# A change to a kernel

A Trainium2 kernel in raw Bass. Each change is traced through the code before it is run; then its result is given, and at the end why.

## The inputs

From the reference program:

~~~python
D_MODEL = 1024
BATCH = 1
SEQ = 256
DEPTH = 2
MIX_WIDTH = D_MODEL
HEAD_DIM = 64
ATTN_WIDTH = D_MODEL // 2
N_Q_HEADS = ATTN_WIDTH // HEAD_DIM
N_KV_HEADS = N_Q_HEADS // 4
KV_WIDTH = N_KV_HEADS * HEAD_DIM
WINDOW = 128
BLOCK = 128
ROPE_THETA = 500000.0
ROPE_DIM = HEAD_DIM // 4
CONV_WIDTH = D_MODEL // 4
CONV_K = 3
POOL_WIDTH = D_MODEL // 4
POOL_WINDOWS = (2, 4, 8, 16)
POOL_GROUP = POOL_WIDTH // len(POOL_WINDOWS)
IN_WIDTH = ATTN_WIDTH + 2 * KV_WIDTH + 3 * CONV_WIDTH + POOL_WIDTH
IN_SPLITS = (ATTN_WIDTH,
             ATTN_WIDTH + KV_WIDTH,
             ATTN_WIDTH + 2 * KV_WIDTH,
             ATTN_WIDTH + 2 * KV_WIDTH + CONV_WIDTH,
             ATTN_WIDTH + 2 * KV_WIDTH + 2 * CONV_WIDTH,
             ATTN_WIDTH + 2 * KV_WIDTH + 3 * CONV_WIDTH)
PEER_HEADS = 8
PEER_NKEYS = 128
PEER_EXPERTS = PEER_NKEYS * PEER_NKEYS
PEER_QDIM = 256
PEER_TOPK = 16
PEER_CHUNK = 128
EPS = 1e-6
MASK_VALUE = -1e30
DEPTH_2 = 1
MIX_WIDTH_2 = D_MODEL
def setup_inputs(seed=0):
    out = dict(first_inputs(seed))
    for name, value in second_inputs(seed + 1).items():
        if name != "x":
            out[name + "_2"] = value
    return out
def setup_inputs(seed=0):
    import zlib
    import numpy as np
    out = dict(_drawn_inputs(seed))
    spreads = {}
    factors = {'norm1_g': 3.465,
     'norm2_g': 3.67,
     'q_norm_g': 8.0,
     'k_norm_g': 8.0,
     'attn_sink': 8.0,
     'mix_norm_w_2': 2.824,
     's5_lambda_re_2': 64.0,
     's5_lambda_im_2': 37.752,
     's5_log_dt_2': 38.032,
     's5_b_re_2': 52.384,
     's5_b_im_2': 52.056,
     's5_c_re_2': 54.224,
     's5_c_im_2': 52.008,
     'ssd_conv_b_2': 6.32,
     'ssd_d_2': 168.807,
     'ssd_norm_w_2': 4.289,
     'xa_norm_w_2': 8.0,
     'mem_norm_w_2': 8.0,
     'ffn_norm_w_2': 4.759,
     'ffn_conv_b_2': 33.946,
     'final_norm_w_2': 21.977}
    for name, (base, spread) in spreads.items():
        noise = np.random.default_rng([zlib.crc32(name.encode()), seed]).standard_normal(out[name].shape)
        drawn = base * np.exp(spread * noise) if base else spread * noise
        out[name] = __import__('jax').numpy.asarray(drawn.astype(out[name].dtype))
    for name, factor in factors.items():
        out[name] = (out[name] * factor).astype(out[name].dtype)
    return out
~~~

## The kernel

This version passes the check below. Parts that the changes do not touch are left out, as marked.

~~~python
import math
from contextlib import ExitStack
import concourse.bass as bass
from concourse import mybir
ALU = mybir.AluOpType
ACT = mybir.ActivationFunctionType
F32 = mybir.dt.float32
F32R = mybir.dt.float32r
I32 = mybir.dt.int32
U32 = mybir.dt.uint32
AX_X = mybir.AxisListType.X
P = 128
T = 256
TT = T // P
D = 1024
KD = D // P
# ... lines 17 to 20 left out
HIGHS = 4
# ... lines 22 to 26 left out
U_WQ, N_WQ = 72, 16
# ... lines 28 to 37 left out
AHEAD = 22
AHEAD_PICK = 11
# ... lines 40 to 60 left out
PRE = 3
def expert_unit(i):
    if i < 2 * AHEAD:
        return i if i < 2 else 2 * i - 2 - i % 2
    if i < 4 * AHEAD - 2:
        return 4 * ((i - 2 * AHEAD) // 2) + 4 + i % 2
    return i
def layer_stream(layer):
    first = layer * PER_LAYER
    units, place = [], {}
    for name, u, n in (("in", U_IN, N_IN), ("out", U_OUT, N_OUT), ("wq", U_WQ, N_WQ)):
# ... lines 72 to 78 left out
    after = (layer + 1) * PER_LAYER
    rest = [(after + U_ADA + i, i) for i in range(N_ADA)] + [(after + U_ADB + i, 16 + i) for i in range(N_ADB - HOISTED)]
    return own + rest if layer + 1 < DEPTH else own
PLACES = [layer_stream(layer) for layer in range(DEPTH)]
# ... lines 83 to 85 left out
STARTS = [sum(len(units) for units, _ in PLACES[:n]) for n in range(DEPTH + 1)]
# ... lines 87 to 90 left out
    def mark(self, ins, name):
        self.n[name] = self.n.get(name, 0) + 1
        ins.then_inc(self.sems(name), 1)
# ... lines 94 to 96 left out
    def wait(self, name, value):
        self.eng.wait_ge(self.sems(name), value)
def program(nc, wstream, consts, mixconst, crow, xT, memT, pos, vec2, s5b, s5c, wglu, wdt, out):
    ctx = ExitStack()
    with ctx:
# ... lines 102 to 114 left out
        HOT = nc.alloc_sbuf_tensor_at("one_hots", [P, HIGHS, D], F32, offset=-(-nc.sbuf_base // 32) * 32)
        RING_HI = sb("ring_hi", [P, HIGHS, D], F32R)
# ... lines 117 to 119 left out
        CST = sb("consts_sb", [P, C_COLS])
# ... lines 121 to 124 left out
        RS = sb("rstd", [P, 3, T])
# ... lines 126 to 128 left out
        J = sb("routes", [P, 3, T])
        PS = ctx.enter_context(nc.psum_tensor("banks", [P, 8, 512], F32))
        SPILL = nc.dram_tensor("spill", (DEPTH, AHEAD, P, 512), F32, kind="Internal").ap()
        CROW_KEPT = nc.dram_tensor("c_row_kept", (P, D), F32, kind="Internal").ap()
        RAW = [RS[:, 0:2, :].rearrange("p a t -> p (a t)"), PK[:, 0:512], J[:, 0:2, :].rearrange("p a t -> p (a t)")]
# ... lines 134 to 138 left out
        def S(name):
            if name not in named:
                named[name] = pools[0][len(named)]
            return named[name]
# ... lines 143 to 156 left out
        iota = CST[:, C_IOTA:C_IOTA + P]
# ... lines 158 to 189 left out
        class Tiles:
            def __init__(self):
                self.n = 0
            def bank(self, pe):
                return self.bank_after(pe, "bank_emptied")
# ... lines 195 to 214 left out
        def parts_of(u):
            return RING_HI[:, u % HIGHS, :], RING_LO[:, u % SLOTS, :]
# ... lines 217 to 246 left out
        def split_high(act, u, fresh):
            arrived(act.eng, u)
            if not fresh:
                act.eng.wait_ge(units_used, u - HIGHS + 1)
            act.mark(act.eng.activation(RING_HI[:, u % HIGHS, :], RING[:, u % SLOTS, :], ACT.Copy), "high")
        def split_low(v, u, n):
            v.wait("high", n + 1)
            v.mark(v.eng.tensor_tensor(RING_LO[:, u % SLOTS, :], RING[:, u % SLOTS, :],
                                       RING_HI[:, u % HIGHS, :].bitcast(F32), ALU.subtract), "split")
        def operand_high(act, hi, full, n, ready, name):
            for k in range(n):
                act.wait(ready, k + 1)
                act.mark(act.eng.activation(hi[:, k, :], full[:, k, :], ACT.Copy), name)
        def operand_low(v, lo, full, hi, n, name, done):
            for k in range(n):
                v.wait(name, k + 1)
                v.mark(v.eng.tensor_tensor(lo[:, k, :], full[:, k, :], hi[:, k, :].bitcast(F32), ALU.subtract), done)
# ... lines 264 to 276 left out
        def norm_inverse(v, width, name, bank=1):
            v.wait(name + "_sum", 1)
            v(nc.vector.tensor_scalar(RS[:, 0, :], PS[:, bank, 0:T], 1.0 / width, EPS, ALU.mult, ALU.add),
              name + "_var")
            v(nc.vector.reciprocal(RS[:, 1, :], RS[:, 0, :]), name + "_inverse")
        def norm_root(act, name):
            act.wait(name + "_inverse", 1)
            act(nc.scalar.activation(RS[:, 2, :], RS[:, 1, :], ACT.Sqrt), name + "_rstd")
        def norm_apply(v, dst, src, gain, shift, name):
            v.wait(name + "_rstd", 1)
            v(nc.vector.tensor_tensor(dst, src, RS[:, 2:3, :].to_broadcast([P, KD, T]), ALU.mult),
# ... lines 288 to 312 left out
        def spread_rstd(pe):
            pe.wait_ge(S("x_rstd"), 1)
            for tt in range(TT):
                mm = pe.matmul(PS[:, 0, tt * P:(tt + 1) * P], RT[:, 2 + tt:3 + tt].to_broadcast([P, P]), ident,
# ... lines 317 to 321 left out
        def flow_low(v, dst, shift, k):
            v.wait("h_high", k + 1)
            if shift is None:
                i = nc.vector.tensor_tensor(H_LO[:, k, :], dst[:, k, :], H_HI[:, k, :].bitcast(F32), ALU.subtract)
            else:
                i = nc.vector.scalar_tensor_tensor(H_LO[:, k, :], dst[:, k, :], col(shift, k),
                                                   H_HI[:, k, :].bitcast(F32), ALU.add, ALU.subtract)
# ... lines 329 to 336 left out
        def high_flow(act, src, shift):
            for k in range(KD):
                act.wait("h_scaled", k + 1)
                if shift is None:
                    i = nc.scalar.activation(H_HI[:, k, :], src[:, k, :], ACT.Copy)
# ... lines 342 to 373 left out
        with nc.Block() as block:
# ... lines 375 to 406 left out
            def _(sc):
# ... lines 408 to 419 left out
                for u in range(PRE):
                    split_high(act, u, True)
# ... lines 422 to 461 left out
        for layer in range(DEPTH):
            S_IN, S_OUT, S_WQ, S_EXP = (STARTS[layer] + PLACES[layer][1][n] for n in ("in", "out", "wq", "exp"))
            S_END = S_EXP + N_EXP
# ... lines 465 to 486 left out
            with nc.Block() as block:
# ... lines 488 to 661 left out
                def _(sc):
                    act = Steps(sc, S)
                    high_flow(act, H, MOD[:, 0:8])
                    def next_high(i):
                        split_high(act, S_IN + i, False)
                    def drain(i):
                        sc.wait_ge(units_used, used(S_IN + i))
                        src = PS[:, 2 + i % 3, 0:T]
                        if i < VALUES:
                            gain = L_KG if i == 0 else L_QG
                            act.mark(sc.activation(QSQ[:, i, :], src, ACT.Square), "qk_squares")
                            act.mark(sc.activation(Z[:, i, :], src, ACT.Copy, scale=LV[:, gain:gain + 1]), "z_copied")
                        elif i in (POOLED, POOLED + 1):
                            act.mark(sc.activation(PU[:, i - POOLED, 8:8 + T], src, ACT.Copy), "z_copied")
                        else:
                            act.mark(sc.activation(Z[:, i, :], src, ACT.Copy), "z_copied")
# ... lines 678 to 687 left out
                    def probs_copy(hh):
                        act.wait("probs_turned", hh + 1)
                        act.mark(sc.activation(PT[:, hh, :, :].rearrange("p a b -> p (a b)"), PS[:, 6 + hh % 2, :],
                                               ACT.Copy), "probs_taken")
                    def attended_high(j):
                        act.wait("attended", j + 1)
                        act.mark(sc.activation(MIX_HI[:, j, :], PS[:, j % 2, 0:T], ACT.Copy), "mix_high")
                    split_high(act, S_IN + PRE, True)
# ... lines 696 to 714 left out
                    act.mark(sc.activation(VP[:, :, 0, 0:64], vt[:, :, 0, :], ACT.Copy), "v_padded")
                    act.mark(sc.activation(VP[:, :, 1, 64:128], vt[:, :, 1, :], ACT.Copy), "v_padded")
# ... lines 717 to 728 left out
                    split_high(act, S_OUT, False)
# ... lines 730 to 735 left out
                    split_high(act, S_OUT + 1, False)
# ... lines 737 to 739 left out
                    split_high(act, S_OUT + 2, False)
# ... lines 741 to 744 left out
                    for i in range(2):
                        act.mark(sc.activation(MIX_HI[:, 6 + i, :], PS[:, 5, i * T:(i + 1) * T], ACT.Copy,
                                               scale=LV[:, L_PSC + i:L_PSC + i + 1]), "pool_high")
                    for i in range(2):
                        act.wait("conv_mixed", i + 1)
                        act.mark(sc.activation(MIX_HI[:, 4 + i, :], MIX[:, 4 + i, :], ACT.Copy), "conv_high")
                    attended_high(3)
                    split_high(act, S_OUT + 3, False)
                    for i in range(N_OUT):
                        if i + HIGHS < N_OUT + PRE:
                            split_high(act, S_OUT + i + HIGHS, False)
# ... lines 756 to 759 left out
                def _(dve):
# ... lines 761 to 784 left out
                    def maxes(j):
# ... lines 786 to 790 left out
                        v.mark(dve.tensor_tensor(ESK[:, o], LV[:, s], MX[:, o], ALU.subtract), "maxes")
                    def probabilities(j):
# ... lines 793 to 797 left out
                        v.mark(dve.tensor_tensor(SC[:, o, :], SC[:, o, :], SUM[:, o].unsqueeze(2).to_broadcast([P, 4, T]),
                                                 ALU.mult), "probs")
                    def attended_low(j):
                        v.wait("mix_high", j + 1)
                        v.mark(dve.tensor_tensor(MIX_LO[:, j, :], PS[:, j % 2, 0:T], MIX_HI[:, j, :].bitcast(F32),
                                                 ALU.subtract), "mix_low")
# ... lines 804 to 811 left out
                    v.mark(dve.tensor_copy(KEY_ROWS.rearrange("p t (h d) -> p t h d", h=2),
                                           QI[:, 16:20].rearrange("p (h t) -> p t h", t=2).unsqueeze(3)
                                           .to_broadcast([P, 2, 2, 64])), "key_rstd")
# ... lines 815 to 858 left out
                    v.mark(dve.tensor_tensor(PL, PL, PU[:, :, 8:8 + T], ALU.subtract), "pooled")
# ... lines 860 to 879 left out
                    for i in range(2):
                        v.mark(dve.scalar_tensor_tensor(MIX_LO[:, 6 + i, :], PS[:, 5, i * T:(i + 1) * T],
                                                        LV[:, L_PSC + i:L_PSC + i + 1], MIX_HI[:, 6 + i, :].bitcast(F32),
                                                        ALU.mult, ALU.subtract), "pool_low")
# ... lines 884 to 886 left out
                    for i in range(2):
                        v.wait("conv_high", i + 1)
                        v.mark(dve.tensor_tensor(MIX_LO[:, 4 + i, :], MIX[:, 4 + i, :], MIX_HI[:, 4 + i, :].bitcast(F32),
                                                 ALU.subtract), "conv_low")
# ... lines 891 to 899 left out
                                                        X[:, i, :], ALU.mult, ALU.add), "x_mixed")
                        if i + HIGHS < N_OUT + PRE:
                            split_low(v, S_OUT + i + HIGHS, N_IN + i + HIGHS - PRE)
                        modulation(12 + 3 * i // 2, 12 + 3 * (i + 1) // 2)
                    if layer == 0:
                        v.wait("modulated", N_LATE)
                        v(dve.tensor_tensor(MOD[:, 24:40], MOD[:, 24:40], LV[:, L_BADA + 24:L_BADA + 40], ALU.add), "mod")
                        v(dve.tensor_scalar(S1G[:, 8:16], MOD[:, 32:40], 1.0, None, ALU.add), "mod")
                        v(dve.tensor_tensor(S1G[:, 8:16], S1G[:, 8:16], LV[:, L_N2:L_N2 + 8], ALU.mult), "mod")
                    token_inverse(v)
                    v.wait("x_mixed", N_OUT)
                    v.wait("rstd_spread", 1)
            end_of_block()
            a = Arena()
            Q = a(16, T)
            KS = a(32, P)
            V16 = a(32, 16)
            I16 = a(32, 16, dt=U32)
            I16F = a(32, 16)
            CAND = a(16, 16, 16)
            TOP = a(16, 16)
            POS, PA, PB = a(16, 16, dt=U32), a(16, 16, dt=U32), a(16, 16, dt=U32)
            AF, BF = a(T), a(T)
            OH = a(T, 16)
            SEL = a(2, T)
            GT = a(16, 16)
            GS = a(16)
# ... lines 927 to 939 stand in the diff
                    stream(sp, S_WQ + SLOTS, S_EXP)
                    def spill(p):
                        sp.wait_ge(S("ahead_gelu"), p + 1)
                        sp.dma_start(SPILL[layer, p], STAGE[:, p % 2, :]).then_inc(spilled[p % 2], 16)
                    for i in range(2 * AHEAD + SLOTS):
                        stream(sp, S_EXP + i, S_EXP + i + 1)
                        if i >= SLOTS + 3 and i % 2:
                            spill((i - SLOTS - 3) // 2)
                        if i == 2 * AHEAD:
                            for p in range(2):
                                sp.wait_ge(spilled[p], kept + 16)
                                if p == 1:
                                    sp.wait_ge(S("keys_copied"), 8)
                                sp.dma_start(RAW[p], SPILL[layer, p]).then_inc(S(f"reloaded{p}"), 16)
                    spill(AHEAD - 1)
                    for p in range(2):
                        sp.wait_ge(S(f"reloaded{p}"), 16)
                @block.tensor
                def _(pe):
                    tiles = Tiles()
                    tiles.n = PRE
                    def keys(h):
                        pe.wait_ge(S("q_copied"), 2 * h + 2)
                        if h >= 2:
                            pe.wait_ge(S("keys_copied"), h - 1)
                        for m in range(4):
                            tt, half = m // 2, m % 2
# ... lines 967 to 970 left out
                    for h in range(1, 8):
                        for i in range(PRE if h == 1 else 2 * h, 2 * h + 2):
                            b = tiles.bank_after(pe, "q_copied")
# ... lines 974 to 976 left out
                    keys(7)
                    tiles.n = 0
                    def ahead():
                        for p in range(AHEAD):
                            if p >= 2:
                                pe.wait_ge(S("ahead_gelu"), p - 1)
                            for e in range(2):
                                u = S_EXP + 2 * p + e
                                arrived(pe, u)
                                if p + e == 0:
                                    pe.wait_ge(S("h_whole"), KD)
                                for k in range(KD):
                                    mm = pe.matmul(PS[:, 6 + p % 2, e * T:(e + 1) * T],
                                                   RING[:, u % SLOTS, k * P:(k + 1) * P], H32[:, k, :],
                                                   start=(k == 0), stop=(k == KD - 1))
                                    if k == KD - 1:
                                        mm.then_inc(units_used, 1)
                                    yield
                    first = ahead()
                    for _ in range(2 * KD * AHEAD_PICK):
                        next(first)
                    for i in range(3):
                        pe.wait_ge(S("by_tile"), i + 1)
                        b = tiles.bank(pe)
                        for tt in range(TT):
                            mm = pe.transpose(PS[:, b, tt * P:(tt + 1) * P], PICK[:, i, tt * P:(tt + 1) * P], ident)
# ... lines 1003 to 1016 stand in the diff
                        pass
                @block.scalar
                def _(sc):
                    act = Steps(sc, S)
                    high_flow(act, H32, MOD[:, 24:32])
                    split_high(act, S_WQ + PRE, True)
                    for k in range(KD):
                        act.wait("h_low", k + 1)
                        act.mark(sc.activation(H32[:, k, :], H32[:, k, :], ACT.Identity, bias=col(MOD[:, 24:32], k)),
                                 "h_whole")
                    nxt = Drain(sc)
                    def keys(h):
                        act.wait("key_scored", h + 1)
                        act.mark(sc.activation(KS[:, 4 * h:4 * h + 4, :].rearrange("p a b -> p (a b)"),
                                               PS[:, h % 2, :], ACT.Copy), "keys_copied")
                    for i in range(N_WQ):
                        sc.wait_ge(units_used, used(S_WQ + i))
                        act.mark(sc.activation(Q[:, i, :], PS[:, nxt(), 0:T], ACT.Copy), "q_copied")
                        if i + HIGHS < N_WQ:
                            split_high(act, S_WQ + i + HIGHS, False)
                        if i % 2 and i >= 3:
                            keys(i // 2 - 1)
                    keys(7)
                    nxt.n = 0
                    def ahead_gelu(p):
                        sc.wait_ge(units_used, used(S_EXP + 2 * p + 1))
                        if p >= 2:
                            sc.wait_ge(spilled[p % 2], kept + 16 * (p // 2))
                        act.mark(sc.activation(STAGE[:, p % 2, :], PS[:, 6 + p % 2, :], ACT.Gelu), "ahead_gelu")
                    def by_tile(i, src):
                        act.wait("routed", i + 1)
                        act.mark(sc.activation(PICK[:, i, :].rearrange("p (t h k) -> p h t k", h=8, t=TT),
                                               src.rearrange("p (h t k) -> p h t k", h=8, t=TT), ACT.Copy),
                                 "by_tile")
                    for p in range(6):
                        ahead_gelu(p)
                    act.wait("centred", 1)
                    act(sc.activation(GT, GT, ACT.Exp), "gate_exp")
                    for p in range(6, 9):
                        ahead_gelu(p)
                    by_tile(0, SEL[:, 0, :])
                    for p in range(9, AHEAD_PICK):
                        ahead_gelu(p)
                    by_tile(1, SEL[:, 1, :])
# ... lines 1061 to 1077 stand in the diff
                    act.wait("g_copied", GROUPS)
# ... lines 1079 to 1089 stand in the diff
                    norm_flow(v, H32, S1G[:, 8:16], MOD[:, 24:32])
                    split_low(v, S_WQ + PRE, 0)
                    def top16(rows, src, val, idx):
                        for half in range(2):
                            o = slice(8 * half, 8 * half + 8)
                            for r in rows:
                                v.mark(dve.max(val[:, r, o], src(r)), "top")
                            v.wait("top", v.n["top"])
                            for r in rows:
                                v.mark(dve.max_index(idx[:, r, o], val[:, r, o], src(r)), "top")
                            if half == 0:
                                for r in rows:
                                    v.mark(dve.match_replace(src(r), val[:, r, o], src(r), -3e38), "top")
                            v.wait("top", v.n["top"])
                    for h in range(8):
                        for i in (2 * h, 2 * h + 1):
                            if i + HIGHS < N_WQ:
                                split_low(v, S_WQ + i + HIGHS, i + HIGHS - PRE)
                        if h >= 1:
                            v.wait("keys_copied", h)
                            top16(range(4 * h - 4, 4 * h), lambda r: KS[:, r, :], V16, I16)
                    v.wait("keys_copied", 8)
                    top16(range(28, 32), lambda r: KS[:, r, :], V16, I16)
                    v(dve.tensor_copy(I16F, I16), "pick")
                    pair = V16.rearrange("p (g h) k -> p g h k", h=2)
                    v(dve.tensor_tensor(CAND, pair[:, :, 0, :].unsqueeze(3).to_broadcast([P, 16, 16, 16]),
                                        pair[:, :, 1, :].unsqueeze(2).to_broadcast([P, 16, 16, 16]), ALU.add), "pick")
                    flat = CAND.rearrange("p g i j -> p g (i j)")
                    top16(range(16), lambda r: flat[:, r, :], TOP, POS)
                    v(dve.tensor_tensor(GT, TOP, TOP[:, :, 0:1].to_broadcast([P, 16, 16]), ALU.subtract), "centred")
                    v(dve.tensor_scalar(PA, POS, 4, None, ALU.logical_shift_right), "pick")
                    v(dve.tensor_scalar(PB, POS, 15, None, ALU.bitwise_and), "pick")
                    ipair = I16F.rearrange("p (g h) k -> p g h k", h=2)
                    for n, (pi, pf) in enumerate(((PA, AF), (PB, BF))):
                        v(dve.tensor_copy(pf, pi.rearrange("p a b -> p (a b)")), "pick")
                        v(dve.tensor_tensor(OH, pf.unsqueeze(2).to_broadcast([P, T, 16]),
                                            iota16.unsqueeze(1).to_broadcast([P, T, 16]), ALU.is_equal), "pick")
                        oh4 = OH.rearrange("p (g k) j -> p g k j", g=16)
                        v(dve.tensor_tensor(oh4, oh4, ipair[:, :, n, :].unsqueeze(2).to_broadcast([P, 16, 16, 16]),
                                            ALU.mult), "pick")
                        v(dve.tensor_reduce(SEL[:, n, :], OH, AX_X, ALU.add), "routed")
                    v.wait("gate_exp", 1)
# ... lines 1132 to 1145 stand in the diff
                    v.wait("split", highs + PRE)
            end_of_block()
            with nc.Block() as block:
                E, E_LO, E_HI = WK[:, :, 0:512], WK_LO[:, :, 0:512], WK_LO[:, :, 512:1024]
                CROWX = AR[:, 0:D]
                ADAX = [AR[:, D * (b + 1):D * (b + 2)] for b in range(4)]
                Y = AR[:, P * T - 2 * D:P * T].rearrange("p (a d) -> p a d", a=TT)
                hoisted = hoisted_units(layer)
                @block.sync
                def _(sp):
                    def reload(p):
                        if p >= 3:
                            sp.wait_ge(S("weighted"), p - 2)
                        sp.wait_ge(spilled[p % 2], kept + 16 * (p // 2 + 1))
                        sp.dma_start(RAW[p % 3], SPILL[layer, p]).then_inc(S(f"reloaded{p % 3}"), 16)
                    reload(2)
                    def hoist(k):
                        if k == 0:
                            sp.wait_ge(S("weighted"), 10)
                            sp.dma_start(CROWX, CROW_KEPT).then_inc(S("c_row"), 16)
                        if 0 <= k < len(hoisted):
                            if k >= 4:
                                sp.wait_ge(S("hoisted"), k - 3)
                            sp.dma_start(ADAX[k % 4], wstream[hoisted[k][0]]).then_inc(S(f"ada{k % 4}"), 16)
                    k = 0
                    for i in range(V0 + SLOTS, N_EXP + SLOTS):
                        stream(sp, S_EXP + i, S_EXP + i + 1)
                        if i < 4 * AHEAD + 2:
                            if i > V0 + SLOTS and i % 2:
                                reload((i - V0 - SLOTS - 1) // 2 + 3)
                                if i > V0 + SLOTS + 20:
# ... lines 1177 to 1186 left out
                def _(pe):
                    def made_before(pe, i, r):
                        if i >= V0 + PRE or i < V0:
                            pe.wait_ge(S("split"), r * SLOTS + (i + 1 - V0 - PRE))
                    def first_product(i, r, bank):
                        for e in range(2):
                            made_before(pe, i + e, r)
                            unit_product(pe, PS[:, bank, e * T:(e + 1) * T], S_EXP + i + e, H_HI, H_LO)\
                                .then_inc(units_used, 1)
                    def second_product(i, r, s, j, first=False, last=False):
                        pe.wait_ge(S("gated"), j + 1)
                        for e in range(2):
                            made_before(pe, i + e, r)
                            o = slice(e * T, (e + 1) * T)
                            unit_wide(pe, S_EXP + i + e, E_HI[:, s, o], E_LO[:, s, o], first and e == 0,
                                      last and e == 1, "y_bank" if last and e == 1 else None)\
                                .then_inc(units_used, 1)
                    def step(r, q, gelu=True):
                        j = r * 2 + q
                        if gelu:
                            pe.wait_ge(S("gelu_done"), j - AHEAD)
                        first_product(2 + 4 * q, r, 1 - q)
                        second_product(4 + 4 * q, r, q, j)
                    for p in range(AHEAD - 1):
                        second_product(V0 + 2 * p, 0, p % 2, p, first=(p == 0))
                    step(AHEAD // 2 - 1, 1, False)
                    step(AHEAD // 2, 0, False)
                    step(AHEAD // 2, 1)
                    with pe.Fori(AHEAD // 2 + 1, 31) as r:
# ... lines 1216 to 1232 left out
                def _(sc):
                    def high(i, r):
                        u = S_EXP + i
                        sc.wait_ge(loaded[u % SLOTS], 16 * (u // SLOTS + 1) + 16 * r)
                        sc.wait_ge(units_used, r * SLOTS + (u - HIGHS + 1))
                        sc.activation(RING_HI[:, u % HIGHS, :], RING[:, u % SLOTS, :], ACT.Copy)\
                            .then_inc(S("high"), 1)
                    def e_high(j, s):
                        sc.wait_ge(S("weighted"), j + 1)
                        sc.activation(E_HI[:, s, :], E[:, s, :], ACT.Copy).then_inc(S("e_high"), 1)
                    def step(r, q):
                        j, i = r * 2 + q, 4 * q
                        high(2 + i, r)
                        sc.wait_ge(units_used, r * SLOTS + (S_EXP + i))
# ... lines 1247 to 1251 left out
                    for p in range(AHEAD - 1):
                        if p == PRE // 2:
                            for q in range(2):
                                sc.wait_ge(spilled[q], kept + 16 * (AHEAD // 2))
                        if 2 * p >= PRE:
                            high(V0 + 2 * p, 0)
                        if 2 * p + 1 >= PRE:
                            high(V0 + 2 * p + 1, 0)
                        e_high(p, p % 2)
                    high(4 * AHEAD - 2, 0)
                    high(4 * AHEAD - 1, 0)
                    high(4 * AHEAD, 0)
                    e_high(AHEAD - 1, 1)
                    high(4 * AHEAD + 1, 0)
                    with sc.Fori(AHEAD // 2, 31) as r:
# ... lines 1267 to 1270 left out
                    sc.wait_ge(units_used, S_EXP + 252)
# ... lines 1272 to 1279 left out
                    for n in range(2):
                        for tt in range(TT):
# ... lines 1282 to 1285 left out
                            act.mark(sc.activation(Y[:, tt, n * 512:(n + 1) * 512], PS[:, 4 + 2 * tt + n, :], ACT.Copy),
# ... lines 1287 to 1294 left out
                def _(dve):
                    def low(i, r):
                        u = S_EXP + i
                        dve.wait_ge(S("high"), r * SLOTS + (i + 1 - V0 - PRE))
                        dve.tensor_tensor(RING_LO[:, u % SLOTS, :], RING[:, u % SLOTS, :],
                                          RING_HI[:, u % HIGHS, :].bitcast(F32), ALU.subtract).then_inc(S("split"), 1)
                    def weight_ahead(p):
                        if p >= 2:
                            dve.wait_ge(S(f"reloaded{p % 3}"), 16 * (p // 3 + p % 3 // 2))
                        if p >= 2:
                            dve.wait_ge(units_used, used(S_EXP + V0 + 2 * (p - 2) + 1))
# ... lines 1306 to 1308 left out
                    def weight(j, s):
                        dve.wait_ge(S("gelu_done"), j + 1 - AHEAD)
# ... lines 1311 to 1313 left out
                    def rest(j, s):
                        dve.wait_ge(S("e_high"), j + 1)
                        dve.tensor_tensor(E_LO[:, s, :], E[:, s, :], E_HI[:, s, :].bitcast(F32), ALU.subtract)\
                            .then_inc(S("gated"), 1)
# ... lines 1318 to 1335 left out
                    for p in range(AHEAD - 1):
                        if p:
                            if 2 * p >= PRE:
                                low(V0 + 2 * p, 0)
                            low(V0 + 2 * p + 1, 0)
# ... lines 1341 to 1343 left out
                    low(4 * AHEAD - 2, 0)
                    weight_ahead(AHEAD - 1)
                    low(4 * AHEAD - 1, 0)
                    low(4 * AHEAD, 0)
                    rest(AHEAD - 1, 1)
                    low(4 * AHEAD + 1, 0)
                    modulate(AHEAD - 1)
                    for r in range(AHEAD // 2, 31):
# ... lines 1352 to 1418 left out
        with nc.Block() as block:
# ... lines 1420 to 1427 left out
            def _(pe):
# ... lines 1429 to 1469 left out
                def rows(n):
# ... lines 1471 to 1477 left out
                    for m in range(4):
                        h = 4 * (n % 3) + m
                        mm = pe.matmul(PS[:, 5 - 5 * (n % 2), m * P:(m + 1) * P],
                                       DA[:, c, h:h + 1].to_broadcast([P, P]), tri, start=True, stop=True)
# ... lines 1482 to 1541 left out
                pe.wait_ge(S("bank_emptied"), tiles.n)
# ... lines 1543 to 1567 left out
            def _(sc):
# ... lines 1569 to 1576 left out
                def drain(i):
                    sc.wait_ge(units_used, used(I_IN + i))
                    src = PS[:, 2 + i % 3, 0:T]
                    if i < FIRST_C:
                        act.mark(sc.activation(ZU[:, i, :], src, ACT.Copy), "drained")
                    elif i < FIRST_Z:
                        c = CHANNELS[i - FIRST_C]
                        sc.activation(XP[:, c, 3:3 + T], src, ACT.Copy)
                        act.mark(sc.activation(XC[:, c, :], src, ACT.Copy, scale=V2[:, W_CW + 42 + c:W_CW + 43 + c]),
                                 "drained")
                    else:
                        act.mark(sc.activation(ZU[:, i - FIRST_Z + 2, :], src, ACT.Silu), "drained")
                        if i >= N_IN2 - HIGHS:
                            split_high(act, I_OUT + i - (N_IN2 - HIGHS), True)
                def fold(j0, j1):
                    for j in range(j0, j1):
                        sc.activation(CRF[:, j, :], SCM[:, 0, j, :], ACT.Copy, scale=C8[11][:, j:j + 1])
                        act.mark(sc.activation(CRI[:, j, :], SCM[:, 0, j, :], ACT.Copy, scale=C8[12][:, j:j + 1]),
# ... lines 1595 to 1598 left out
                act(sc.activation(TAB[:, :, 2, :], TAB[:, :, 0, :], ACT.Copy, scale=-1.0), "table_negated")
# ... lines 1600 to 1641 left out
                act(sc.activation(RS[:, 2, :], RS[:, 1, :], ACT.Sqrt), "ssd_rstd")
                act.wait("bank_emptied", at["ssd_y"])
                for f in range(2):
                    act.wait("glu", f + 1)
                    act.mark(sc.activation(MIX[:, f, :], PS[:, 2 + (at["ssd_y"] + f) % 4, 0:T], ACT.Sigmoid),
                             "bank_emptied")
                act.wait("mixed", 8)
                act(sc.activation(MIX_HI2[:, 0:2, :], MIX[:, 0:2, :], ACT.Copy), "mix_high")
                act(sc.activation(RT[:, 0:1], EPS_COL, ACT.Sqrt), "root_table")
                for i in range(8):
                    if i + HIGHS < 8 + PRE:
                        split_high(act, I_OUT + i + HIGHS, False)
# ... lines 1654 to 1656 left out
            def _(dve):
# ... lines 1658 to 1674 left out
                for k in range(8):
                    r = 2 ** k
                    src = TAB[:, :, 0:2, 0:r]
                    ck = RED2[:, k, :].unsqueeze(2).unsqueeze(3).to_broadcast([P, 8, 2, r])
                    sk = RED[:, k, :].unsqueeze(2).unsqueeze(3).to_broadcast([P, 8, 2, r])
                    v.mark(dve.tensor_tensor(CKU[:, :, :, 0:r], src, ck, ALU.mult), "s5")
                    v(dve.tensor_tensor(SKU[:, :, :, 0:r], src, sk, ALU.mult), "s5")
                    v.mark(dve.tensor_tensor(TAB[:, :, 0, r:2 * r], CKU[:, :, 0, 0:r], SKU[:, :, 1, 0:r], ALU.subtract),
# ... lines 1683 to 1700 left out
                tt_(fim, fim, t0, ALU.subtract)
# ... lines 1702 to 1705 left out
                def fold(j0, j1):
                    for j in range(j0, j1):
# ... lines 1708 to 1710 left out
                        v(dve.scalar_tensor_tensor(SCM[:, 1, j, :], SCM[:, 1, j, :], nfre[:, j:j + 1], CRI[:, j, :],
                                                   ALU.mult, ALU.subtract), "s5")
                v.wait("dt_raw", 1)
                raw = S1.rearrange("p (a b) -> p a b", a=2)
                v(dve.tensor_tensor(raw, PS[:, 5, 0:24].rearrange("p (a b) -> p a b", a=2),
                                    V2[:, W_DTB:W_DTB + 12].unsqueeze(1).to_broadcast([P, 2, 12]), ALU.add),
# ... lines 1717 to 1735 left out
                v(dve.tensor_tensor(DA, DTM, NEGA.unsqueeze(1).to_broadcast([P, 2, 12]), ALU.mult), "da")
                def scan(j):
# ... lines 1738 to 1742 left out
                    decay = mag[:, j:j + 1].to_broadcast([P, T])
# ... lines 1744 to 1749 left out
                def segment(n):
                    v.wait("rows", n + 1)
                    c = n // 3
                    for m in range(4):
                        h = 4 * (n % 3) + m
                        v.mark(dve.scalar_tensor_tensor(SEG[:, c, h, :], PS[:, 5 - 5 * (n % 2), m * P:(m + 1) * P],
                                                        ACS[:, c, h:h + 1], causal, ALU.subtract, ALU.add), "segs")
# ... lines 1757 to 1768 left out
                v(dve.tensor_tensor(DEC, LAST[:, 0, :], ACS[:, 0, :], ALU.subtract), "decay_in")
# ... lines 1770 to 1797 left out
                nxt = Drain(dve)
                for g in range(4):
                    v.wait("cb", g + 1)
                    v(dve.tensor_copy(CB[:, g, :], PS[:, nxt(), 0:384]), "bank_emptied")
                v.wait("seg_exp", 1)
                for g in range(4):
                    hs = slice(3 * g, 3 * g + 3)
                    for c, o in ((0, 0), (1, T)):
                        v.mark(dve.tensor_tensor(M[:, hs, o:o + P], SEG[:, c, hs, :],
                                                 CB[:, g:g + 1, o:o + P].to_broadcast([P, 3, P]), ALU.mult), "decayed")
# ... lines 1808 to 1814 left out
                for s in range(TT):
                    for n, m in ((0, 4), (4, 2)):
                        v.wait("x_turned", 2 * s + n // 4 + 1)
                        b = nxt()
                        src = PS[:, b, 0:m * P].rearrange("p (i h d) -> p i h d", i=m, h=2)
                        for q in range(2):
                            hsl = slice(2 * n + q, 2 * (n + m) + q - 1, 2)
                            i = dve.tensor_tensor(XD[:, s, hsl, 64 * q:64 * q + 64], src[:, :, q, :],
                                                  DTM[:, s, hsl].unsqueeze(2).to_broadcast([P, m, 64]), ALU.mult)
                            v.mark(i, "x_dt" if q == 0 else "bank_emptied")
# ... lines 1825 to 1829 left out
                for i in range(6):
                    v.wait("ssd_y", i + 1)
                    v(dve.scalar_tensor_tensor(MIX[:, 2 + i, :], XC[:, i, :], V2[:, W_SD + i:W_SD + i + 1],
                                               PS[:, nxt(), 0:T], ALU.mult, ALU.add), "bank_emptied")
# ... lines 1834 to 1836 left out
                for i in range(6):
                    v(dve.scalar_tensor_tensor(MIX[:, 2 + i, :], MIX[:, 2 + i, :], V2[:, W_SN + i:W_SN + i + 1],
                                               RS[:, 2, :], ALU.mult, ALU.mult), "mixed")
# ... lines 1840 to 1842 left out
                v.mark(dve.tensor_tensor(MIX_LO[:, 2:8, :], MIX[:, 2:8, :], MIX_HI2[:, 2:8, :].bitcast(F32),
                                         ALU.subtract), "mix_low")
                v.wait("bank_emptied", at["ssd_y"] + 2)
                for f in range(2):
                    nxt()
                    v.mark(dve.tensor_tensor(MIX[:, f, :], MIX[:, f, :], UY[:, f, :], ALU.mult), "mixed")
                v.n["bank_emptied"] = nxt.n
                v.wait("mix_high", 1)
                v.mark(dve.tensor_tensor(MIX_LO[:, 0:2, :], MIX[:, 0:2, :], MIX_HI2[:, 0:2, :].bitcast(F32),
                                         ALU.subtract), "mix_low")
                for i in range(8):
                    dve.wait_ge(units_used, used(I_OUT + i))
                    v.mark(dve.tensor_tensor(X[:, i, :], PS[:, nxt(), 0:T], X[:, i, :], ALU.add), "x_mixed")
# ... lines 1856 to 1871 left out
        with nc.Block() as block:
# ... lines 1873 to 1877 left out
            def _(pe):
# ... lines 1879 to 1885 left out
                pe.wait_ge(S("bank_emptied"), 16)
# ... lines 1887 to 1914 left out
                for c in range(8):
                    b = tiles.bank(pe)
                    pe.wait_ge(S("bank_emptied"), 16 + c // 2 + 1)
# ... lines 1918 to 1925 left out
            def _(sc):
# ... lines 1927 to 1930 left out
                split_high(act, I_XQ + PRE, True)
                norm_root(act, "mem")
                operand_high(act, MN_HI, MN, KD, "mem_applied", "mem_high")
                nxt = Drain(sc)
                for i in range(16):
                    sc.wait_ge(units_used, used(I_XQ + i))
                    dst = QX[:, i, :] if i < 8 else KX[:, i - 8, :]
                    act.mark(sc.activation(dst, PS[:, nxt(), 0:T], ACT.Copy), "bank_emptied")
                    split_high(act, I_XQ + i + HIGHS, False)
                for k in range(HIGHS, 8 + HIGHS):
                    split_high(act, I_XV + k, False)
                sc.wait_ge(units_used, used(I_XV + 7))
                for n in range(4):
                    act.mark(sc.activation(VX[:, n // 2, (n % 2) * 512:(n % 2 + 1) * 512], PS[:, 4 + n, :], ACT.Copy),
# ... lines 1945 to 1951 left out
                for c in range(8):
                    act.wait("bank_emptied", 20 + c + 1)
                    act.mark(sc.activation(OX_HI[:, c, :], OX[:, c, :], ACT.Copy), "o_high")
                act(sc.activation(RT[:, 0:1], EPS_COL, ACT.Sqrt), "root_table")
                for i in range(8):
                    if i + HIGHS < 8 + PRE:
                        split_high(act, I_XO + i + HIGHS, False)
# ... lines 1959 to 1961 left out
            def _(dve):
# ... lines 1963 to 1976 left out
                for h in range(4):
                    v.wait("exps", 2 * h + 2)
                    v(dve.reciprocal(SUM[:, 2 * h:2 * h + 2], SUM[:, 2 * h:2 * h + 2]), "inverse")
                    v(dve.tensor_tensor(EX[:, 2 * h:2 * h + 2, :], EX[:, 2 * h:2 * h + 2, :],
                                        SUM[:, 2 * h:2 * h + 2].unsqueeze(2).to_broadcast([P, 2, T]), ALU.mult), "probs")
                nxt = Drain(dve)
                nxt.n = 16
                v.n["bank_emptied"] = 16
                for h in range(4):
                    v.wait("probs_turned", h + 1)
                    v(dve.tensor_copy(PTX[:, h, :, :].rearrange("p a b -> p (a b)"), PS[:, nxt(), :]), "bank_emptied")
                for c in range(8):
                    v.wait("attended", c + 1)
                    v(dve.tensor_copy(OX[:, c, :], PS[:, nxt(), 0:T]), "bank_emptied")
                operand_low(v, OX_LO, OX, OX_HI, 8, "o_high", "o_low")
                for i in range(8):
                    dve.wait_ge(units_used, used(I_XO + i))
                    v.mark(dve.tensor_tensor(X[:, i, :], PS[:, nxt(), 0:T], X[:, i, :], ALU.add), "x_mixed")
# ... lines 1995 to 2004 left out
        with nc.Block() as block:
# ... lines 2006 to 2044 left out
            def _(sc):
                act = Steps(sc, S)
                high_flow(act, H, None)
                split_high(act, I_FFN + PRE, True)
                act.wait("cleared", 1)
                for f in range(N_FF):
# ... lines 2051 to 2053 left out
                    act.mark(sc.activation(GP[:, f % 2, 2:2 + T], PS[:, 2 + f % 2, 0:T], ACT.Copy), "g_copied")
# ... lines 2055 to 2057 left out
                    if 3 * f + 4 < 3 * N_FF:
                        split_high(act, I_FFN + 3 * f + 4, False)
                    act.wait("hidden", f + 1)
                    act.mark(sc.activation(F_HI[:, f % 2, :], F[:, f % 2, :], ACT.Copy), "hidden_high")
                    for i in (5, 6):
                        if 3 * f + i < 3 * N_FF:
                            split_high(act, I_FFN + 3 * f + i, False)
# ... lines 2065 to 2069 left out
            def _(dve):
# ... lines 2071 to 2073 left out
                for f in range(N_FF):
                    s = f % 2
                    v.wait("g_copied", f + 1)
# ... lines 2077 to 2090 left out
                    v.mark(dve.tensor_tensor(F_LO[:, s, :], F[:, s, :], F_HI[:, s, :].bitcast(F32), ALU.subtract),
# ... lines 2092 to 2136 left out
def kernel(**inputs):
# ... lines 2138 to 2149 left out
    for l in range(DEPTH):
# ... lines 2151 to 2173 left out
        ws[b + U_WQ:b + U_WQ + N_WQ] = tiles(g["peer_wq"][l])
# ... lines 2175 to 2241 left out
~~~

## The check

Each version is built for the chip and then run in the instruction-level simulator with its race detector on. The run must end, and the outputs must be finite and agree with the reference within bounds. A version can fail by a data race, a semaphore race, a deadlock, NaN or inf, wrong values, a read of memory that it has not written, or a refusal by the build. The simulator fills memory that was never written with NaN and refuses most reads of bytes that still belong to an earlier tile.

## Change 1, to the kernel above

~~~diff
--- before.py
+++ after.py
@@ -927,13 +927,17 @@
             PICK = a(3, T)
             G = AR[:, :].rearrange("p (i t) -> p i t", i=P)
             HOTS, GROUPS = HIGHS - 1, T // 4
+            HALVES = 2 * GROUPS
             V0 = 2 * AHEAD
             slot_of = [(S_EXP + V0 + q) % HIGHS for q in range(HIGHS)]
-            hots = [HOT[:, slot_of[(q - GROUPS) % HOTS], :].rearrange("p (m t i) -> p m t i", m=2, t=4) for q in range(HOTS)]
+            slots = [slot_of[(q - HALVES) % HOTS] for q in range(HOTS)]
+            hots_r = [RING_HI[:, q, :].rearrange("p (m t i) -> p m t i", m=4, t=2) for q in slots]
+            GATE_LOW, GATE_HIGH = RS[:, 2, :], RING_HI[:, slots[0], 0:T]
+            IOTA_BANK = PS[:, 5, 0:P]
             STAGE = HOT[:, slot_of[HIGHS - 1], :].rearrange("p (s c) -> p s c", s=2)
             kept = 16 * (AHEAD // 2) * layer
             def ahead_by(g):
-                return KD + KD * (2 * (AHEAD - AHEAD_PICK) - 1) * (g + 1) // GROUPS
+                return KD + KD * (2 * (AHEAD - AHEAD_PICK) - 1) * (g + 1) // HALVES
             with nc.Block() as block:
                 @block.sync
                 def _(sp):
@@ -1003,14 +1007,20 @@
                         mm.then_inc(S("routes_turned"), 1)
                     for _ in range(KD):
                         next(first)
-                    for g in range(GROUPS):
+                    for g in range(HALVES):
+                        if g % 2 == 0:
+                            pe.wait_ge(S("low_gated"), g // 2 + 1)
                         pe.wait_ge(S("gated"), g + 1)
-                        if g >= 4:
-                            pe.wait_ge(S("g_copied"), g - 3)
-                        for t in range(4):
-                            mm = pe.matmul(PS[:, g % 4, t * P:(t + 1) * P], hots[g % HOTS][:, 0, t, :],
-                                           hots[g % HOTS][:, 1, t, :], start=True, stop=True)
-                        mm.then_inc(S("g_made"), 1)
+                        if g >= 8 and g % 2 == 0:
+                            pe.wait_ge(S("g_copied"), g // 2 - 3)
+                        for t in range(2):
+                            o = (2 * (g % 2) + t) * P
+                            dst = PS[:, g // 2 % 4, o:o + P]
+                            pe.matmul(dst, hots_r[g % HOTS][:, 0, t, :], hots_r[g % HOTS][:, 2, t, :],
+                                      start=True, stop=False)
+                            mm = pe.matmul(dst, hots_r[g % HOTS][:, 0, t, :], hots_r[g % HOTS][:, 3, t, :],
+                                           start=False, stop=True)
+                        mm.then_inc(S("half_made"), 1)
                         for _ in range(ahead_by(g) - (ahead_by(g - 1) if g else KD)):
                             next(first)
                     for _ in first:
@@ -1061,17 +1071,21 @@
                     by_tile(2, GT.rearrange("p a b -> p (a b)"))
                     for i in range(3):
                         act.wait("routes_turned", i + 1)
-                        act.mark(sc.activation(J[:, i, :], PS[:, nxt(), 0:T], ACT.Copy), "bank_emptied")
+                        b = nxt()
+                        if i == 2:
+                            act.mark(sc.activation(GATE_HIGH, PS[:, b, 0:T], ACT.Copy), "gate_high")
+                        act.mark(sc.activation(J[:, i, :], PS[:, b, 0:T], ACT.Copy), "bank_emptied")
                     p = AHEAD_PICK
                     for g in range(GROUPS):
-                        act.wait("g_made", g + 1)
+                        act.wait("half_made", 2 * g + 2)
                         act.mark(sc.activation(G[:, :, 4 * g:4 * g + 4],
                                                PS[:, g % 4, :].rearrange("p (t i) -> p i t", t=4), ACT.Copy), "g_copied")
-                        if ahead_by(g) >= 2 * KD * (p + 1 - AHEAD_PICK):
+                        if ahead_by(2 * g + 1) >= 2 * KD * (p + 1 - AHEAD_PICK):
                             ahead_gelu(p)
                             p += 1
-                        if g >= GROUPS - PRE:
-                            split_high(act, S_EXP + V0 + g - (GROUPS - PRE), True)
+                        for q in range(PRE):
+                            if (HALVES - PRE + q) // 2 == g:
+                                split_high(act, S_EXP + V0 + q, True)
                     while p < AHEAD:
                         ahead_gelu(p)
                         p += 1
@@ -1079,11 +1093,17 @@
                     act.wait("ahead_gelu", AHEAD)
                 @block.gpsimd
                 def _(pool):
-                    for g in range(GROUPS):
+                    pool.wait_ge(S("gate_low"), 1)
+                    for g in range(HALVES):
                         pool.wait_ge(S("one_hots"), g + 1)
-                        pool.tensor_tensor(hots[g % HOTS][:, 1], hots[g % HOTS][:, 1],
-                                           J[:, 2, 4 * g:4 * g + 4].unsqueeze(2).to_broadcast([P, 4, P]),
-                                           ALU.mult).then_inc(S("gated"), 1)
+                        plain = hots_r[g % HOTS][:, 1].bitcast(F32)
+                        i = pool.tensor_tensor(hots_r[g % HOTS][:, 2], plain,
+                                               J[:, 2, 2 * g:2 * g + 2].unsqueeze(2).to_broadcast([P, 2, P]), ALU.mult)
+                        if g % 2:
+                            i = pool.tensor_tensor(hots_r[g % HOTS][:, 3], plain,
+                                                   GATE_LOW[:, 2 * g:2 * g + 2].unsqueeze(2).to_broadcast([P, 2, P]),
+                                                   ALU.mult)
+                        i.then_inc(S("gated"), 1)
                 @block.vector
                 def _(dve):
                     v = Steps(dve, S)
@@ -1132,14 +1152,22 @@
                     v(dve.tensor_reduce(GS, GT, AX_X, ALU.add), "gate")
                     v(dve.reciprocal(GS, GS), "gate")
                     v(dve.tensor_tensor(GT, GT, GS.unsqueeze(2).to_broadcast([P, 16, 16]), ALU.mult), "routed")
+                    v.wait("q_copied", N_WQ)
+                    v(dve.tensor_copy(IOTA_BANK, iota), "iota_banked")
                     v.wait("bank_emptied", 3)
-                    for g in range(GROUPS):
+                    v(dve.tensor_tensor(GATE_LOW, J[:, 2, :], GATE_HIGH.bitcast(F32), ALU.subtract), "gate_low")
+                    for g in range(HALVES):
                         if g >= HOTS:
-                            v.wait("g_made", g - HOTS + 1)
-                        v.mark(dve.tensor_tensor(hots[g % HOTS], J[:, 0:2, 4 * g:4 * g + 4].unsqueeze(3)
-                                                 .to_broadcast([P, 2, 4, P]),
-                                                 iota.unsqueeze(1).unsqueeze(1).to_broadcast([P, 2, 4, P]),
+                            v.wait("half_made", g - HOTS + 1)
+                        v.mark(dve.tensor_tensor(hots_r[g % HOTS][:, 0:2], J[:, 0:2, 2 * g:2 * g + 2].unsqueeze(3)
+                                                 .to_broadcast([P, 2, 2, P]),
+                                                 IOTA_BANK.unsqueeze(1).unsqueeze(1).to_broadcast([P, 2, 2, P]),
                                                  ALU.is_equal), "one_hots")
+                        if g % 2 == 0:
+                            v.wait("one_hots", g + 1)
+                            v.mark(dve.tensor_tensor(hots_r[g % HOTS][:, 3], hots_r[g % HOTS][:, 1].bitcast(F32),
+                                                     GATE_LOW[:, 2 * g:2 * g + 2].unsqueeze(2).to_broadcast([P, 2, P]),
+                                                     ALU.mult), "low_gated")
                     highs = N_WQ - PRE
                     for q in range(PRE):
                         split_low(v, S_EXP + V0 + q, highs + q)
~~~

### Trace

1. Hunks in order.
   - Setup: HALVES = 128. `hots_r` views three RING_HI slots as [m=4, t=2, i=128] in F32R. GATE_LOW = RS[:, 2, :], GATE_HIGH = the first 256 columns of one slot, IOTA_BANK = PSUM bank 5, and `ahead_by` divides by 128.
   - PE: 128 halves of two tokens, two accumulating matmuls each, into bank `g // 2 % 4`. It waits on `low_gated`, `gated` and `g_copied`, and increments `half_made`.
   - ACT: an extra copy to GATE_HIGH, `half_made` waits, and moved `split_high` calls.
   - Pool: waits on `gate_low`, writes quarter 2, and quarter 3 on odd g.
   - DVE: iota copied to bank 5, GATE_LOW, one-hots to quarters 0 and 1, quarter 3 on even g.

2. Slots. (-128) % 3 = 1, so g = 0, 1, 2 use slot_of[1], [2], [0]. The last halves 125, 126, 127 use slot_of[0], [1], [2]. A slot holds 4*2*128 = 1024 columns, which equals D. STAGE keeps slot_of[3] of HOT. HOT is placed at the aligned SBUF base, just before RING_HI is allocated, which looks like a deliberate alias. Whether it is one or not, none of the three working slots is slot_of[3].

3. Does GATE_HIGH overwrite live weights? ACT writes it after `act.wait("routes_turned", 3)`. PE reaches those transposes after all WQ products, and PE matmuls complete in program order. DVE's own WQ `split_low` reads come before the routes in its program. The slot is free.

4. Is GATE_HIGH read before DVE's half 0 overwrites columns 0..511 of the same slot? DVE waits `bank_emptied` 3. ACT issues the GATE_HIGH copy before the J[2] copy carrying that increment, on a strict FIFO engine. `v(..., "gate_low")` is the marking-and-waiting form, as its use on dependent chains such as reciprocal after reduce implies. The body of Steps is left out. On that reading the overwrite comes after the read.

5. GATE_LOW in RS[:, 2, :]: RAW[0] is `RS[:, 0:2, :]`, so the reload of spilled tiles covers rows 0 and 1 only. The norms that use row 2 (`mem` and `ssd`) come in later blocks. RAW[2] covers J[:, 0:2], but `reload(2)` is issued in the next block. J and GATE_LOW survive all 128 halves.

6. Bank 5. Printed uses such as `2 + (at["ssd_y"] + f) % 4` place the rotating banks at 2..5. The 16 WQ outputs therefore include bank 5, and `v.wait("q_copied", N_WQ)` covers its last read. After `tiles.n = 0` and `nxt.n = 0` the three routes take banks 2, 3, 4. Keys use 0 and 1, `ahead` 6 and 7, halves 0..3. The mapping inside `bank_after` and Drain is left out, but this reading has no second user of bank 5. The DVE write is fp32, and the one-hot instruction has a single PSUM tensor input, within the Trainium skill's PSUM rule for VectorE. GpSimd operands are all SBUF.

7. Handshake by hand. At g = 0 DVE writes quarters 0, 1 (`one_hots` 1), waits for it, then writes quarter 3 (`low_gated` 1). Pool waits `gate_low` 1 and `one_hots` 1, writes quarter 2, `gated` 1. PE waits for both. At g = 1 Pool writes quarters 2 and 3; only the second instruction increments. Can quarter 2 be unfinished at that increment? Each Q7 core handles its share in instruction order, and completion needs every core's writes drained. Both products read quarter 1, written by DVE, so no cross-core Pool dependency arises. PE then sees all four quarters written.

8. Reuse. At g = 3 DVE waits `half_made` 1, which freed half 0's slot. At g = 64 it waits 62, covering halves 0..61, and half 61 was the previous user. At g = 127 it waits 125, covering half 124. Each made half implies `gated`, plus `low_gated` on even g, so Pool and DVE readers are finished too. On even g, DVE's quarter 3 and Pool's quarter 2 are disjoint.

9. PSUM. Half g puts token 2g + t at column (2*(g%2) + t)*128 of bank g//2%4. ACT copies group g to tokens 4g..4g+3 after `half_made` 2g + 2: correct. At half 8 PE waits `g_copied` 1 before reusing bank 0; at half 126 (group 63, bank 3) it waits 60, which covers group 59. Is a pair broken by another `start=True`? Each pair is issued consecutively and closed before the next start; clearing bits leaves the neighbouring data alone. The `ahead` groups live in banks 6 and 7.

10. Ahead counts. `ahead_by(127)` = 8 + 168 = 176 = 2*8*11, exactly the remaining steps. `ahead_by(2g+1)` equals the old `ahead_by(g)`, so the gelu positions stay put. PE starting p = 12 needs `ahead_gelu` 11, done before the ACT loop. A later p starts when the count passes 16*(p-11), while gelu p-2 becomes due 16 counts earlier, about six groups. Do PE and ACT block each other? ACT's group copy needs only halves already made, and PE's bank wait lags by four groups. No cycle appears.

11. Moved splits. (125+q)//2 gives groups 62, 63, 63. At 62 ACT has waited for 126 halves, so slot_of[0] (half 125) is free. At 63 it has waited for all 128. The first two splits are a group later than before, which does not advance any arrival wait. The `high` count stays 13 + q, matching `split_low`.

12. Arithmetic. One-hots are exact in F32R. Quarter 2 is J rounded on the F32R write and quarter 3 carries J minus the rounded gate, so the sum restores nearly full fp32. This assumes Pool rounds as ACT does; the Trainium skill does not say. A mismatch would cost about one F32R rounding in the gate. Shapes [P,2,2,128] and [P,2,128] agree, and every F32R matmul operand is written through an F32R view.

13. Names. `low_gated`, `gate_high`, `iota_banked` and `gate_low` are added, and `half_made` replaces `g_made`: a net four more entries from `pools[0]`. Its size is left out, so exhaustion cannot be decided here. `gate_high` is never waited on, which is harmless. Counts reach 128 and every wait is a monotone threshold.

14. Weighing. No fault is established. The riskiest new access is GATE_HIGH inside half 0's slot, closed by `v.wait("bank_emptied", 3)` and the completed `gate_low` step before the first one-hot write. Remaining doubt lies in the semaphore pool size and in the builder's acceptance of F32R output on Pool. The forecast is that the version passes.

Verdict before the run: it passes the check (chance of passing: 77 in 100).

### Result

The version passed the check. It also gave the right result on a Trainium2 chip.

## Why change 1 passed

A near version read memory that it had not written, or went out of bounds:

~~~text
RuntimeError: Attempt to read data for sbuf tensor one_hots_52 (id: 13) accessed memory that's potentially conflicting with
  - ring_hi (line 103, 
~~~

From that version to this one:

~~~diff
--- before.py
+++ after.py
@@ -932,5 +932,4 @@
             slot_of = [(S_EXP + V0 + q) % HIGHS for q in range(HIGHS)]
             slots = [slot_of[(q - HALVES) % HOTS] for q in range(HOTS)]
-            hots = [HOT[:, q, :].rearrange("p (m t i) -> p m t i", m=4, t=2) for q in slots]
             hots_r = [RING_HI[:, q, :].rearrange("p (m t i) -> p m t i", m=4, t=2) for q in slots]
             GATE_LOW, GATE_HIGH = RS[:, 2, :], RING_HI[:, slots[0], 0:T]
@@ -1098,5 +1097,5 @@
                     for g in range(HALVES):
                         pool.wait_ge(S("one_hots"), g + 1)
-                        plain = hots[g % HOTS][:, 1]
+                        plain = hots_r[g % HOTS][:, 1].bitcast(F32)
                         i = pool.tensor_tensor(hots_r[g % HOTS][:, 2], plain,
                                                J[:, 2, 2 * g:2 * g + 2].unsqueeze(2).to_broadcast([P, 2, P]), ALU.mult)
@@ -1167,5 +1166,5 @@
                         if g % 2 == 0:
                             v.wait("one_hots", g + 1)
-                            v.mark(dve.tensor_tensor(hots_r[g % HOTS][:, 3], hots[g % HOTS][:, 1],
+                            v.mark(dve.tensor_tensor(hots_r[g % HOTS][:, 3], hots_r[g % HOTS][:, 1].bitcast(F32),
                                                      GATE_LOW[:, 2 * g:2 * g + 2].unsqueeze(2).to_broadcast([P, 2, P]),
                                                      ALU.mult), "low_gated")
~~~

Quarter 1 of each working slot is where this could most easily break. `HOT` ("one_hots") and `RING_HI` ("ring_hi") are two tensors over overlapping SBUF bytes. DVE now writes the one-hots as F32R through `hots_r[g % HOTS][:, 0:2]`, and Pool and DVE must read quarter 1 back as plain fp32. The near version read it through `hots[g % HOTS][:, 1]`, a view of `HOT`, although the latest writer of those bytes was `ring_hi`. The simulator refused a read of `one_hots_52` because its bytes conflict with `ring_hi`. The message does not say which of the two reads it was. The fault is likely in either, since both differ in the same way.

This version reads `hots_r[g % HOTS][:, 1].bitcast(F32)` in both places, so writer and reader share one tensor name. The rule, from the check and the message, is that for most reads the simulator requires that bytes are read through the tensor that last wrote them. The waits on `one_hots` do not supply this, because they order the accesses without changing the owner. The kernel before the change wrote and read its one-hots through `HOT` alone, and `STAGE`, in the fourth slot, still does. The near version on a chip: not run.

The trace in hindsight. The forecast was right. Steps 7, 8 and 9 did the most, with handshake, reuse and bank counts that recompute correctly. The deciding risk stayed open: step 2 noticed the overlap of `HOT` and `RING_HI` and left it at "Whether it is one or not", and step 12 checked that operands are written through F32R views without asking under which tensor quarter 1 is read. Steps 4, 6 and 13 rested on the left-out bodies of Steps, the bank helpers and the pool size, and step 12 guessed Pool's rounding. The pass settles that the semaphores fit and the build accepts F32R output on Pool; the chip's right result leaves no visible rounding trouble.

To carry over. When a change moves writes from one of two SBUF tensors that overlap to the other, check that every later read of those bytes goes through the tensor that wrote them, with a bitcast for the dtype.
